# A change to a kernel

A Trainium2 kernel in raw Bass. Each change is traced through the code before it is run; then its result is given, and at the end why.

## The inputs

From the reference program:

~~~python
D_MODEL = 1024
BATCH = 1
SEQ = 256
DEPTH = 2
CHUNK = 64
CONV_CH = 512
CONV_WIDTH = 3
GLA_HEADS = 4
GLA_DK = 64
GLA_DV = 128
GLA_KW = GLA_HEADS * GLA_DK
GLA_VW = GLA_HEADS * GLA_DV
GATE_RANK = 16
GATE_NORMALIZER = 16.0
GATE_LOG_MIN = -1.0
MIX_WIDTH = CONV_CH + GLA_VW
IN_WIDTH = 3 * CONV_CH + 2 * GLA_KW + 2 * GLA_VW + GATE_RANK
IN_SPLITS = (
    CONV_CH,
    2 * CONV_CH,
    3 * CONV_CH,
    3 * CONV_CH + GLA_KW,
    3 * CONV_CH + 2 * GLA_KW,
    3 * CONV_CH + 2 * GLA_KW + GLA_VW,
    3 * CONV_CH + 2 * GLA_KW + 2 * GLA_VW,
)
D_FF = 2816
N_EXPERTS = 8
TOP_K = 2
D_FF_EXPERT = 2816
N_DENSE = (DEPTH + 1) // 2
N_MOE = DEPTH // 2
DEEPNORM_ALPHA = (2.0 * DEPTH) ** 0.25
DEEPNORM_BETA = (8.0 * DEPTH) ** -0.25
LN_EPS = 1e-5
RMS_EPS = 1e-6
N_A = DEPTH // 2
N_B = DEPTH - N_A
PLE_DIM = 256
FOX_HEADS = 16
FOX_HEAD_DIM = D_MODEL // FOX_HEADS
FOX_IN = 3 * D_MODEL + FOX_HEADS
FOX_GATE_BIAS = 3.0
MLA_HEADS = 16
QK_NOPE_DIM = 128
BLOCK_Q = 128
def setup_inputs(seed=0):
    out = dict(first_inputs(seed))
    for name, value in second_inputs(seed + 1).items():
        if name != "x":
            out[name + "_2"] = value
    return out
def setup_inputs(seed=0):
    import zlib
    import numpy as np
    out = dict(_drawn_inputs(seed))
    spreads = {}
    factors = {'gk_b': 8.0,
     'gla_norm_w': 5.828,
     'ple_b_gate_2': 8.0,
     'fox_b_f_2': 44.576,
     'mla_q_norm_2': 8.0,
     'kv_norm_2': 8.0}
    for name, (base, spread) in spreads.items():
        noise = np.random.default_rng([zlib.crc32(name.encode()), seed]).standard_normal(out[name].shape)
        drawn = base * np.exp(spread * noise) if base else spread * noise
        out[name] = __import__('jax').numpy.asarray(drawn.astype(out[name].dtype))
    for name, factor in factors.items():
        out[name] = (out[name] * factor).astype(out[name].dtype)
    return out
~~~

## The kernel

This version passes the check below. Parts that the changes do not touch are left out, as marked.

~~~python
from contextlib import ExitStack
from functools import partial
import numpy as np
import concourse.bass as bass
from concourse import mybir
F32 = mybir.dt.float32
F32R = mybir.dt.float32r
U32 = mybir.dt.uint32
ALU = mybir.AluOpType
ACT = mybir.ActivationFunctionType
AX = mybir.AxisListType
P = 128
S = 256
T = S // P
D = 1024
KD = D // P
DEPTH = 2
# ... lines 18 to 34 left out
NU = FF // FU
EXPERTS = 8
ALPHA = (2.0 * DEPTH) ** 0.25
# ... lines 38 to 54 left out
UNITS = 6
WCOLS = 512
RING = 6
WIDE_RING = 8
DOWN_RING = 4
def expert_pieces():
    order = []
    for e in range(2):
        for u in range(UNITS):
            order += [("both", e, u, q) for q in range(4)] if u == UNITS - 1 else \
                [(kind, e, u, q) for kind in ("gate", "up") for q in range(4)]
            behind = (e, u - 1) if u else ((0, UNITS - 1) if e else None)
# ... lines 67 to 71 left out
PIECES = expert_pieces()
PAIR = len(PIECES)
# ... lines 74 to 76 left out
PAIRS = 4
# ... lines 78 to 123 left out
    half = ROPE // 2
# ... lines 125 to 162 left out
        new.pool, new.acc = self.pool + e.get("pool", 0), self.acc + e.get("acc", 0)
        new.free, new.src = self.free + e.get("free", 0), self.src + e.get("src", 0)
        new.ln, new.lo = self.ln + e.get("ln", 0), self.lo + e.get("lo", 0)
        new.lin = self.lin + e.get("lin", 0)
        return new
def stages():
    plan = [("start", 0), ("ada", 0)]
    for l in range(DEPTH):
        plan += [("turned", l), ("modT", l), ("gla", l), ("trs8", "src"), ("out1", ("w_out", l)),
                 ("ln", ("mod", 2)), ("mod", 3), ("trs8", "src")]
        plan += [("ffn", "dense")] if l % 2 == 0 else [("router", 0), ("moe", 0)]
        plan += [("ln", ("mod", 5))]
        plan += [("adasum", l + 1)] if l + 1 < DEPTH else []
    for i in range(DEPTH):
        plan += [("trs8", "x")] + ([("kvdown", 0)] if i else []) + [("ffn", ("ffn1", i)), ("ln", ("half", 0))]
        plan += [("kvturn", 0), ("tr8", "x"), ("mla", 0), ("out2", ("mla", 0))] if i else \
                [("trs8", "x"), ("fox", 0), ("out1", ("fox", 0))]
# ... lines 180 to 186 stand in the diff
    tallies = [Tally()]
    for kind, _ in plan:
        tallies.append(tallies[-1].after(kind))
    steps = [(kind, arg, t, plan[max(i - 1, 0)][0]) for i, ((kind, arg), t) in enumerate(zip(plan, tallies))]
    def woven(i):
        kinds = [plan[j][0] if j < len(plan) else None for j in range(i, i + 4)]
        if kinds[0] == "ln" and kinds[1] == "trs8":
            return i + 1
        if kinds[0] == "ln" and kinds[1:3] == ["mod", "trs8"]:
# ... lines 196 to 198 left out
    MOE_AT = [kind for kind, _ in plan].index("moe")
# ... lines 200 to 202 left out
    def late_order(i):
        return plan[i][0] == "ffn" and any(plan[j][0] in ("out1", "out2") for j in (i - 3, i - 4))
# ... lines 205 to 211 left out
    with ExitStack() as ctx:
        def sb(name, cols, dt=F32, rows=P):
            return ctx.enter_context(nc.sbuf_tensor(name, [rows, cols], dt))
        def sem(name):
            return ctx.enter_context(nc.semaphore(name))
        G = ctx.enter_context(nc.psum_tensor("G", [P, 2, 512], F32))
        TB = ctx.enter_context(nc.psum_tensor("TB", [P, 2, 512], F32))
        A = ctx.enter_context(nc.psum_tensor("A", [P, 4, 512], F32))
        wide = [sb(f"wide{i}", WSLOT) for i in range(RW)]
        down = [sb(f"down{i}", DSLOT) for i in range(RD)]
        xs = sb("x_tok", T * D)
# ... lines 223 to 238 left out
        BIG = 2 * 4096
# ... lines 240 to 242 left out
        def split_tensor(name, cols, at):
# ... lines 244 to 248 left out
        packed_hi = split_tensor("packed_hi", 1024, pack_at + 4 * 1536)
        packed_lo = split_tensor("packed_lo", 1024, arena_at + 4 * 7168)
# ... lines 251 to 313 left out
        src = area(4096, T, D)
# ... lines 315 to 323 left out
        mod = area(BIG, 6, D)
# ... lines 325 to 339 left out
        moe_sum = area(BIG, T, D)
# ... lines 341 to 414 left out
        dve_step = sem("dve_step")
# ... lines 416 to 426 left out
        rows_in = sem("ada_rows_spread")
# ... lines 428 to 480 left out
        x_ready = sem("x_normed_late")
# ... lines 482 to 490 left out
        tile0_summed = sem("ffn_tile0_summed")
        moe_full = [sem(f"moe_full{j}") for j in range(WIDE_RING)]
        moe_down_full = [sem(f"moe_down_full{j}") for j in range(DOWN_RING)]
        moe_used = sem("moe_piece_used")
# ... lines 495 to 497 left out
        moe_hi = sem("moe_hidden_hi_ready")
        moe_lo = sem("moe_hidden_lo_ready")
        moe_packed = sem("moe_packed_out_ready")
        moe_scattered = sem("moe_scattered")
        moe_added = sem("moe_added")
        moe_packed_lo = sem("moe_packed_out_lo_ready")
        moe_routed = sem("moe_routing_weights_ready")
        moe_slot_sum = sem("moe_slot_weights_summed")
        moe_slot_w = sem("moe_slot_weights_ready")
        moe_back_turned = sem("moe_put_back_turned")
# ... lines 508 to 768 left out
        def _(pe):
# ... lines 770 to 1089 left out
            def run_dense(n, second_half, latent, late):
# ... lines 1091 to 1208 left out
                def tail():
# ... lines 1210 to 1257 left out
            def run_packed(n):
                def up_piece(p, kind, e, u, q, bank):
                    at = PIECE_AT[kind, e, u, q]
                    pe.wait_ge(lo_ready, n.lo + p * PAIR + at + 1)
# ... lines 1262 to 1267 left out
                    last.then_inc(moe_used, 1)
                def down_product(p, e, u, between=None):
                    pe.wait_ge(moe_lo, p * 2 * UNITS + e * UNITS + u + 1)
                    if u == 0 and p:
                        pe.wait_ge(moe_added, 2 * (2 * p + e - 1))
                    for q in range(unit_chunks(u)):
# ... lines 1274 to 1276 left out
                        pe.wait_ge(lo_ready, n.lo + p * PAIR + at + 1)
# ... lines 1278 to 1281 left out
                        last.then_inc(moe_used, 1)
# ... lines 1283 to 1298 left out
                def slot_weights(p):
# ... lines 1300 to 1304 left out
                    for e in range(2):
                        for t in range(T):
                            col = 2 * p + e
                            last = mm(bank[:, e:e + 1], pick[:, t * S + e * P:t * S + e * P + P].bitcast(F32),
# ... lines 1309 to 1320 stand in the diff
                    last.then_inc(moe_scattered, 1)
                def gather(p, j):
                    if j == 0:
                        pe.wait_ge(moe_picked, p + 1)
                        if p:
                            pe.wait_ge(moe_added, 2 * (2 * p - 1))
# ... lines 1327 to 1393 left out
            def run_all(n, i):
                def up_piece(kind, e, u, q):
                    at = PIECE_AT[kind, e, u, q]
                    pe.wait_ge(lo_ready, i * PAIR + (n.lo + at + 1))
# ... lines 1398 to 1403 left out
                    last.then_inc(moe_used, 1)
                def down_product(e, u):
                    pe.wait_ge(moe_lo, i * (2 * UNITS) + (e * UNITS + u + 1))
                    if e and u == 0:
                        pe.wait_ge(moe_added, i * 2 + 1)
                    for q in range(unit_chunks(u)):
                        at = PIECE_AT["down", e, u, q]
                        pe.wait_ge(lo_ready, i * PAIR + (n.lo + at + 1))
# ... lines 1412 to 1417 left out
                        last.then_inc(moe_used, 1)
# ... lines 1419 to 1804 left out
        def _(act):
# ... lines 1806 to 1808 left out
            def link(ins):
                step[0] += 1
                ins.then_inc(act_step, 1)
                act.wait_ge(act_step, step[0])
# ... lines 1813 to 1825 left out
            def attention(n, m, tg0, max0, fox):
                banks = bank_filled(FOX_D if fox else VH)
                for i in range(GROUPS + 5):
# ... lines 1829 to 1839 left out
                    for at, (j, t, b) in enumerate(banks):
                        if j == i - 4:
                            hi, _, bank = heads_halves(fox, t, b)
                            act.wait_ge(acc_done, n.acc + at + 1)
                            nc.scalar.activation(hi, bank, ACT.Copy).then_inc(heads_hi, 1)
# ... lines 1845 to 1862 left out
            def rounder(n, past, third_free, by_tile=False):
                def piece(j, c, q):
# ... lines 1865 to 1887 left out
                    nc.scalar.activation(to[:, :], raw, ACT.Copy).then_inc(hi_ready, 1)
                return piece
            def run_packed(n, next_piece):
                def round_piece(p, at):
# ... lines 1892 to 1894 left out
                    nc.scalar.activation(w_hi[at % RING][:, :], raw, ACT.Copy).then_inc(hi_ready, 1)
# ... lines 1896 to 1900 left out
                def turned(p, e, u):
# ... lines 1902 to 1904 left out
                    nc.scalar.activation(hth[:, 0:cols], TB[:, unit % 2, 0:cols], ACT.Copy).then_inc(moe_hi, 1)
                def back(p):
                    act.wait_ge(moe_back_turned, p + 1)
                    if p:
                        act.wait_ge(moe_scattered, 4 * p)
                    nc.scalar.activation(put_back[:, :], TB[:, 1, :], ACT.Copy) \
                        .then_inc(moe_back, 1)
                def outputs(p, e):
                    if p or e:
# ... lines 1914 to 1919 stand in the diff
                                         A[:, 0 if p else gather_bank(j), :].rearrange("p (k e s) -> p k e s", k=2, e=2),
                                         ACT.Copy) \
                        .then_inc(moe_u_hi, 1)
                def behind(p, at):
                    kind, e, u, q = PIECES[at]
                    act.wait_ge(moe_used, p * PAIR + at + 1)
# ... lines 1926 to 1948 left out
                for p in range(PAIRS):
                    for at in range(PAIR):
                        if p == 0 and at < 2:
                            continue
# ... lines 1953 to 1964 stand in the diff
                    loaded, per_pair = raw_loads(at)
                    act.wait_ge(full, i * per_pair + loaded)
                    act.wait_ge(moe_used, i * PAIR + (at + 1))
                    nc.scalar.activation(w_hi[at % RING][:, :], raw, ACT.Copy).then_inc(hi_ready, 1)
                def behind(at):
# ... lines 1970 to 1972 left out
                    act.wait_ge(moe_used, i * PAIR + (at + 1 + RING))
# ... lines 1974 to 1994 left out
            def run_dense(n, tail, late):
# ... lines 1996 to 1999 left out
                def turned(j, c):
                    act.wait_ge(t_done, c + (n.tg + 1))
                    nc.scalar.activation(hth[:, :], TB[:, (n.tg + j) % 2, :], ACT.Copy).then_inc(act_ready, 1)
# ... lines 2003 to 2046 left out
            def read_bank(g, dst, cols):
                act.wait_ge(g_done, g + 1)
                nc.scalar.activation(flat(dst), G[:, g % 2, 0:cols], ACT.Copy).then_inc(g_read, 1)
# ... lines 2050 to 2093 left out
            for index, (kind, arg, n, before) in enumerate(steps):
# ... lines 2095 to 2217 left out
                elif kind == "moe":
                    act.wait_ge(dve_ready, n.dve)
                    full = act.value_load(crowded[0:1, 0:1], min_val=0, max_val=1)
                    next_piece = dense_rounder(steps[index + 3][2])
# ... lines 2222 to 2401 left out
        def _(dve):
            V = nc.vector
            step = [0]
            def link(ins):
                step[0] += 1
                ins.then_inc(dve_step, 1)
                dve.wait_ge(dve_step, step[0])
# ... lines 2409 to 2431 left out
            def attention(n, m, g0, tg0, max0, act0, fox):
                banks = bank_filled(FOX_D if fox else VH)
                mask = con[:, CONST_COLS["open"][0]:CONST_COLS["causal"][1]]
                for i in range(GROUPS + 5):
                    if i < GROUPS:
# ... lines 2437 to 2444 left out
                        if fox:
                            V.tensor_tensor(part, bank, shut, ALU.add).then_inc(g_read, 1)
                        else:
                            V.scalar_tensor_tensor(out=part, in0=bank, scalar=float((NOPE + ROPE) ** -0.5), in1=shut,
                                                   op0=ALU.mult, op1=ALU.add).then_inc(g_read, 1)
# ... lines 2450 to 2458 left out
                    for at, (j, t, b) in enumerate(banks):
                        if j == i - 4:
                            hi, lo, bank = heads_halves(fox, t, b)
                            dve.wait_ge(heads_hi, (0 if fox else 4) + at + 1)
                            V.tensor_tensor(lo, bank, hi.bitcast(F32), ALU.subtract).then_inc(acc_free, 1)
# ... lines 2464 to 2473 left out
            def linear_rest(n, c, q, slots=range(6)):
                at = q % 2
                dve.wait_ge(hi_ready, n.lo + 4 * c + q + 1)
                V.tensor_tensor(l_lo[at][:, :], wide[(n.w + slots[c]) % RW][:, q * 1024:(q + 1) * 1024],
                                l_hi[at][:, :].bitcast(F32), ALU.subtract).then_inc(lo_ready, 1)
            def sum_rows(l, group, bank):
# ... lines 2480 to 2485 left out
                V.tensor_tensor(ada_rows[:, :], bank, mod[:, 2 * group, 0:512], ALU.add).then_inc(ada_rows_ready, 1)
# ... lines 2487 to 2497 left out
            def resters(n, units, past, by_tile=False):
                def piece(j, c, q):
# ... lines 2500 to 2509 left out
                    V.tensor_tensor(w_lo[to][:, :], raw, w_hi[to][:, :].bitcast(F32), ALU.subtract).then_inc(lo_ready, 1)
                return piece
            def source_low(t):
                dve.wait_ge(moe_src_hi, t + 1)
                V.tensor_tensor(l_lo[t][:, :], src[:, t, :], l_hi[t][:, :].bitcast(F32), ALU.subtract) \
                    .then_inc(moe_src_lo, 1)
            def route_weights(n):
# ... lines 2517 to 2525 left out
                for t in range(T):
                    last = V.tensor_tensor(route[:, t, :], route[:, t, :], scratch[:, t, :], ALU.add)
                last.then_inc(moe_routed, 1)
                dve.wait_ge(moe_routed, 1)
            def late_norm(layer, t, half):
                xt = x[:, t, :]
                if half == 0:
                    V.scalar_tensor_tensor(out=xt, in0=xt, scalar=mv[:, t, 0:1], in1=lnp[:, 0:D],
                                           op0=ALU.subtract, op1=ALU.mult).then_inc(x_centred, 1)
                else:
# ... lines 2536 to 2542 stand in the diff
                                    ALU.subtract).then_inc(lo_ready, 1)
                def product(p, e, u, up, cols):
                    unit = p * 2 * UNITS + e * UNITS + u
                    dve.wait_ge(moe_silu, unit + 1)
                    V.scalar_tensor_tensor(out=gated[:, unit % 2, 0:cols], in0=sg[:, 0:cols], scalar=slot_w[:, e:e + 1],
                                           in1=up, op0=ALU.mult, op1=ALU.mult).then_inc(moe_product, 1)
                def turned(p, e, u):
# ... lines 2550 to 2552 left out
                    V.tensor_tensor(htl[:, 0:cols], TB[:, unit % 2, 0:cols], hth[:, 0:cols].bitcast(F32),
                                    ALU.subtract).then_inc(moe_lo, 1)
                def add(p, e, t, bank):
                    first = p == 0 and e == 0
                    dve.wait_ge(moe_scattered, 2 * (2 * p + e) + t + 1)
                    acc = A[:, bank:bank + 2, :].rearrange("p h c -> p (h c)")
                    if first:
                        V.tensor_copy(moe_sum[:, t, :], acc).then_inc(moe_added, 1)
                    else:
                        V.tensor_tensor(moe_sum[:, t, :], moe_sum[:, t, :], acc, ALU.add).then_inc(moe_added, 1)
# ... lines 2563 to 2573 left out
                    V.tensor_copy(slot_w, G[:, 0, 0:2] if p else TB[:, 1, 0:2]).then_inc(moe_slot_w, 1)
                    dve.wait_ge(moe_slot_w, p + 1)
                def output_low(p, e):
# ... lines 2577 to 2582 stand in the diff
                                  A[:, 1 if p else gather_bank(j) + 1, :].rearrange("p (k e s) -> p k e s", k=2, e=2)) \
                        .then_inc(moe_u_lo, 1)
                def behind(p, at):
                    kind, e, u, q = PIECES[at]
                    dve.wait_ge(moe_used, p * PAIR + at + 1)
                    if kind == "gate" and q == 3 and unit_before(e, u):
                        turned(p, *unit_before(e, u))
                    if kind == "up" and q == 1 and u in (1, 2) and (p or e):
                        add(*((p, 0) if e else (p - 1, 1)), u - 1, 0 if e else 2)
# ... lines 2592 to 2599 left out
                    if kind == "both" and q == 3:
                        product(p, e, u, G[:, 1, FU:2 * FU], FU)
                        if e and p < PAIRS - 1:
                            gathered(p + 1, 0)
                            slot_weights(p + 1)
                    if kind == "down" and e == 1 and u == UNITS - 2:
                        if q == 1:
                            turned(p, 1, UNITS - 1)
                        if q < 3 and p < PAIRS - 1:
                            gathered(p + 1, q + 1)
# ... lines 2610 to 2616 stand in the diff
                rest(0, 1)
                gathered(0, 2)
                gathered(0, 3)
                for at in (2, 3):
                    rest(0, at)
                route_weights(steps[MOE_AT - 1][2])
                for p in range(PAIRS):
                    for at in range(PAIR):
                        if p == 0 and at < 4:
                            continue
                        if p or at >= RING:
                            behind(p - 1 if at < RING else p, (at - RING) % PAIR)
# ... lines 2629 to 2644 stand in the diff
                    V.tensor_tensor(w_lo[at % RING][:, :], raw_piece(n, at)[0], w_hi[at % RING][:, :].bitcast(F32),
                                    ALU.subtract).then_inc(lo_ready, 1)
                def product(e, u, at, cols):
                    dve.wait_ge(moe_silu, i * (2 * UNITS) + (e * UNITS + u + 1))
                    for t in range(T):
                        last = V.scalar_tensor_tensor(out=gated[:, t, 0:cols], in0=gated[:, t, 0:cols],
                                                      scalar=route[:, t, bass.ds(i * 2 + e, 1)], in1=G[:, t, at:at + cols],
                                                      op0=ALU.mult, op1=ALU.mult)
                    last.then_inc(moe_product, 1)
# ... lines 2654 to 2659 left out
                def behind(at):
# ... lines 2661 to 2663 left out
                    dve.wait_ge(moe_used, i * PAIR + (at + 1 + RING))
# ... lines 2665 to 2671 left out
                    if ends and u == UNITS - 1:
                        for t in range(T):
                            acc = A[:, 2 * t:2 * t + 2, :].rearrange("p h c -> p (h c)")
                            last = V.tensor_tensor(moe_sum[:, t, :], moe_sum[:, t, :], acc, ALU.add)
                        last.then_inc(moe_added, 1)
                        dve.wait_ge(moe_added, i * 2 + (e + 1))
                for at in range(PAIR):
                    if at >= RING:
                        behind(at - RING)
# ... lines 2681 to 2687 stand in the diff
                    V.tensor_tensor(hid[:, 0, t, :], sgt[:, t, :], G[:, t, FU:2 * FU], ALU.mult).then_inc(g_read, 1)
                def turned(j, c):
                    dve.wait_ge(act_ready, c * 3 + (n.act + 3))
                    V.tensor_tensor(htl[:, :], TB[:, (n.tg + j) % 2, :], hth[:, :].bitcast(F32), ALU.subtract) \
                        .then_inc(t_evac, 1)
                def turned_tile(t):
# ... lines 2694 to 2699 left out
                    V.tensor_tensor(lo, TB[:, tg % 2, :].rearrange("p (f s) -> p f s", f=2)[at], hi.bitcast(F32),
                                    ALU.subtract).then_inc(t_evac, 1)
                def add_row(j, c, group):
# ... lines 2703 to 2710 left out
                    V.scalar_tensor_tensor(out=sums, in0=row_slot[group][:, :], scalar=condT[:, bass.ds(c - 2, 1)], in1=sums,
                                           op0=ALU.mult, op1=ALU.add).then_inc(row_added, 1)
                def step(j, c):
# ... lines 2714 to 2724 stand in the diff
                        if dense:
                            for part in range(4):
# ... lines 2727 to 2771 left out
            def ple_rest(n, p):
                hi, lo = ple_tiles(p)
                dve.wait_ge(hi_ready, n.lo + p + 1)
                V.tensor_tensor(lo[:, :], wide[(n.w + p // 4) % RW][:, p % 4 * 1024:(p % 4 + 1) * 1024], hi[:, :].bitcast(F32),
                                ALU.subtract).then_inc(lo_ready, 1)
            def ple_gate(n, c, t):
                dve.wait_ge(g_done, n.g + 2 * c + t + 1)
                V.tensor_tensor(gt[:, t, c * 512:(c + 1) * 512], ple_bank(n, c, t), bgate[:, c * 512:(c + 1) * 512],
                                ALU.add).then_inc(g_read, 1)
            def lower_half(kind, n, i, groups, before=None):
                hi, lo = (v[:, :].rearrange("p (k s) -> p k s", k=4 * groups) for v in (uh, ul))
                t, j = turn_order(i, groups, before)
                at = (slice(None), slice(4 * j, 4 * j + 4), slice(t * P, (t + 1) * P))
                if before == "gla" and i < T:
                    hi, lo = halfhv, halflv
                    at = (slice(None), slice(None), slice(t * P, (t + 1) * P))
                dve.wait_ge(act_ready, n.act + i + 1)
                V.tensor_tensor(lo[at], TB[:, (n.tg + i) % 2, :].rearrange("p (k s) -> p k s", k=4),
                                hi[at].bitcast(F32), ALU.subtract).then_inc(t_evac, 1)
            def modulate_turned(l):
# ... lines 2792 to 2794 left out
                V.tensor_scalar(mod_cols[:, 2:4], rows[:, 2:4], 1.0, None, ALU.add).then_inc(ada_cols, 1)
# ... lines 2796 to 2798 left out
                def times_plus(k):
                    V.tensor_scalar(whole[:, k, :].rearrange("p (t s) -> p t s", t=T),
                                    A[:, k // 4:4:2, k % 4 * P:(k % 4 + 1) * P],
                                    mod_cols[:, 2 + k // 4, k % 4:k % 4 + 1], mod_cols[:, k // 4, k % 4:k % 4 + 1],
                                    ALU.mult, ALU.add).then_inc(mod_done, 1)
# ... lines 2804 to 2815 left out
            def fold(n):
                dve.wait_ge(s_ln, 32 * (n.ln + 1))
                dve.wait_ge(rows_in, 32 * (2 * (n.ln // 2) + 2))
                link(V.scalar_tensor_tensor(out=area(D, D), in0=mod[:, 4, :], scalar=1.0, in1=lnp[:, D:2 * D],
                                            op0=ALU.add, op1=ALU.mult))
                V.tensor_tensor(mod[:, 3, :], mod[:, 3, :], area(D, D), ALU.add).then_inc(norm_folded, 1)
                V.scalar_tensor_tensor(out=mod[:, 4, :], in0=mod[:, 4, :], scalar=1.0, in1=lnp[:, 0:D],
                                       op0=ALU.add, op1=ALU.mult).then_inc(norm_folded, 1)
            def folded(n, t, row):
                dve.wait_ge(norm_folded, 2 * (n.ln // 2 + 1))
# ... lines 2826 to 2828 left out
                V.scalar_tensor_tensor(out=src[:, t, :], in0=src[:, t, :], scalar=rstd[:, t, 0:1], in1=mod[:, row, :],
                                       op0=ALU.mult, op1=ALU.add).then_inc(src_ready, 2)
            def residual(arg, n, before, t):
                how, which = arg
                if before in ("ffn", "moe") and how == "mod":
                    dve.wait_ge(x_ready, T * (n.ln // 2 + 1))
                acc = A[:, 2 * t:2 * t + 2, :].rearrange("p h c -> p (h c)")
                if before == "moe":
                    acc = moe_sum[:, t, :]
                xt = x[:, t, :]
                if before == "ffn":
                    dve.wait_ge(*((down_used, n.d) if t else (tile0_summed, n.d // NU)))
                if how in ("mod", "gate"):
                    delta = src[:, t, :] if how == "mod" else gt[:, t, :]
                    if how == "mod":
                        dve.wait_ge(rows_in, 32 * (2 * (n.ln // 2) + which // 2))
                        link(V.scalar_tensor_tensor(out=delta, in0=mod[:, which, :], scalar=1.0, in1=acc,
                                                    op0=ALU.add, op1=ALU.mult))
                    else:
                        if t:
                            ple_gate(steps[index - 1][2], 1, 1)
                        dve.wait_ge(act_ready, n.act - 1 + t)
                        link(V.tensor_tensor(delta, gt[:, t, :], acc, ALU.mult))
                    link(V.scalar_tensor_tensor(out=xt, in0=xt, scalar=ALPHA, in1=delta, op0=ALU.mult, op1=ALU.add))
                elif how == "half":
                    link(V.scalar_tensor_tensor(out=xt, in0=xt, scalar=2.0 * ALPHA, in1=acc, op0=ALU.mult,
# ... lines 2855 to 2860 stand in the diff
                link(last)
                link(V.bn_aggr(mv[:, t, :], stats[:, t].rearrange("p c s -> p (c s)")))
                V.tensor_scalar(ve[:, t, 0:1], mv[:, t, 1:2], (4.0 if arg[0] == "half" else 1.0) * LN_EPS, None,
                                ALU.add).then_inc(dve_ready, 1)
            def normalize(n, t):
                xt = x[:, t, :]
                link(V.scalar_tensor_tensor(out=xt, in0=xt, scalar=mv[:, t, 0:1], in1=lnp[:, 0:D],
                                            op0=ALU.subtract, op1=ALU.mult))
# ... lines 2869 to 2879 stand in the diff
                    dve.wait_ge(acc_free, n.free)
                    add(0)
# ... lines 2882 to 2888 stand in the diff
                    normalize(n, 0)
                else:
# ... lines 2891 to 2906 stand in the diff
                if row is None:
                    normalize(n, 1)
                else:
                    folded(n, 1, row)
                if by_tile:
                    early_rest(behind, 1)
                if before == "ple":
                    early_rest(behind, 0)
# ... lines 2915 to 2917 left out
                dve.wait_ge(src_ready, n.src + 2 * step)
# ... lines 2919 to 2938 left out
            for index, (kind, arg, n, before) in enumerate(steps):
                if kind == "start":
                    V.memset(one, 1.0).then_inc(one_ready, 1)
                elif kind in ("ada", "adasum"):
                    dve.wait_ge(gla_low_hi, arg + 1)
                    V.tensor_tensor(low_lo[:, :], low_raw, low_hi[:, :].bitcast(F32), ALU.subtract).then_inc(gla_low_lo, 1)
# ... lines 2945 to 2953 left out
                elif kind == "gla":
# ... lines 2955 to 2988 left out
                    def mean_square(t):
                        dve.wait_ge(gla_squares, T * arg + t + 1)
                        V.tensor_scalar(ve[:, t, 0:HEADS], ssq[:, t, 0:HEADS], 1.0 / DV, RMS_EPS,
                                        ALU.mult, ALU.add).then_inc(dve_ready, 1)
# ... lines 2993 to 3064 left out
                    def out_rest(p):
# ... lines 3066 to 3069 left out
                        V.tensor_tensor(lo[:, :], wide[(out.w + c) % RW][:, q * 1024:(q + 1) * 1024], hi[:, :].bitcast(F32),
                                        ALU.subtract).then_inc(lo_ready, 1)
# ... lines 3072 to 3102 left out
                elif kind == "ln":
                    for t in range(T):
                        if before != "ffn":
                            dve.wait_ge(acc_done, n.acc - 1 + t)
                        residual(arg, n, before, t)
# ... lines 3108 to 3110 left out
                        dve.wait_ge(s_ln, 32 * (n.ln + 1))
                        normalize(n, t)
                        if t == 0 and index + 1 < len(plan) and plan[index + 1][0] == "adasum":
                            sum_rows(plan[index + 1][1], 0, G[:, 0, :])
# ... lines 3115 to 3121 stand in the diff
                    next_rest = resters(steps[index + 3][2], NU, 0, True)
# ... lines 3123 to 3129 stand in the diff
                        V.memset(moe_sum, 0.0).then_inc(moe_cleared, 1)
                        dve.wait_ge(moe_cleared, 1)
                        for part in range(4):
                            late_norm(1, part // 2, part % 2)
                        with dve.Fori(0, PAIRS) as i:
                            run_all(n, i)
                        for q in range(4):
                            next_rest(0, 0, q)
                        norm(lambda t: None)
                elif kind in ("out1", "out2") and arg[0] != "w_out":
                    chunks = 2 if kind == "out1" else 4
                    for p in range(2, 4 * chunks):
# ... lines 3142 to 3144 left out
                        V.tensor_tensor(lo[:, :], wide[(n.w + c) % RW][:, q * 1024:(q + 1) * 1024], hi[:, :].bitcast(F32),
                                        ALU.subtract).then_inc(lo_ready, 1)
                elif kind == "trs8":
                    groups = 2
                    if index not in tied and before != "gla":
                        for i in range(T * groups):
                            if i == (0 if before == "kvdown" else groups):
                                early_rest(index, 0)
                                if before == "kvdown":
                                    early_rest(index, 1)
                            lower_half(kind, n, i, groups, before)
# ... lines 3156 to 3161 stand in the diff
                    V.tensor_copy(small[:, 144:160], G[:, (n.g + 1) % 2, 0:T * EXPERTS]).then_inc(g_read, 1)
                    dve.wait_ge(g_read, n.g + 2)
                    V.max(top8[:, 0, :], logit[:, 0, :])
                    link(V.max(top8[:, 1, :], logit[:, 1, :]))
                    V.tensor_tensor(gap, top8[:, :, 1], top8[:, :, 0], ALU.subtract).then_inc(dve_ready, 1)
# ... lines 3167 to 3170 left out
                        last = V.tensor_scalar(rtmp[:, t, :], C("experts"), idxf[:, t, 1:2], None, ALU.is_equal)
                    link(last)
                    for t in range(T):
# ... lines 3174 to 3180 stand in the diff
                        dve.wait_ge(g_done, g + 1)
                        link(V.tensor_tensor(slotid[:, t, :], G[:, g % 2, 0:EXPERTS], member[:, t, :], ALU.mult))
                        if t:
                            link(V.tensor_reduce(fullest, G[:, g % 2, EXPERTS:2 * EXPERTS], AX.X, ALU.max))
                        link(V.tensor_scalar(slotid[:, t, :], slotid[:, t, :], -1.0, None, ALU.add))
                        V.tensor_copy(nmax[0:1, 0:1], G[0:1, g % 2, 0:1]).then_inc(g_read, 1)
                    V.tensor_scalar(crowded[:, :], fullest, float(P), None, ALU.is_gt).then_inc(dve_ready, 1)
                elif kind == "fox":
# ... lines 3189 to 3221 left out
                    V.tensor_tensor(fgate_lo[:, :], fgate_raw, fgate_hi[:, :].bitcast(F32), ALU.subtract).then_inc(gate_lo_ready, 1)
# ... lines 3223 to 3250 left out
                elif kind == "ple":
# ... lines 3252 to 3257 left out
                    if index + 3 == KV_AT:
                        for half in range(2):
                            dve.wait_ge(kv_hi_ready, half + 1)
                            cols = slice(half * 4 * KV_COLS, (half + 1) * 4 * KV_COLS)
                            V.tensor_tensor(kv_lo[half][:, :], wide[(n.w + 2) % RW][:, cols], kv_hi[:, cols].bitcast(F32),
                                            ALU.subtract).then_inc(kv_lo_ready, 1)
# ... lines 3264 to 3284 left out
~~~

## The check

Each version is built for the chip and then run in the instruction-level simulator with its race detector on. The run must end, and the outputs must be finite and agree with the reference within bounds. A version can fail by a data race, a semaphore race, a deadlock, NaN or inf, wrong values, a read of memory that it has not written, or a refusal by the build. The simulator fills memory that was never written with NaN and refuses most reads of bytes that still belong to an earlier tile.

## Change 1, to the kernel above

~~~diff
--- before.py
+++ after.py
@@ -180,7 +180,7 @@
         plan += [("ln", ("plain", 0)), ("trs8", "x"), ("ffn", ("ffn2", i)), ("ln", ("half", 0)),
                  ("trs8", "x"), ("ple", i), ("ln", ("gate", 0))]
     return plan
-CLOCK_FILL = {9: (0, 2, 0), 20: (2, 9, 0), 24: (3, 0, 0),
+CLOCK_FILL = {9: (0, 2, 0), 20: (0, 9, 0), 24: (3, 0, 0),
               27: (1, 1, 0), 31: (0, 0, 0), 34: (1, 0, 0), 37: (0, 1, 0), 46: (0, 0, 0), 49: (1, 0, 0)}
 def build(nc, I, out):
     plan = stages()
@@ -1309,12 +1309,14 @@
                                       route[:, t, col:col + 1], t == 0, t == 1)
                     last.then_inc(moe_slot_sum, 1)
                 def scatter(p, e, t, bank):
-                    pe.wait_ge(moe_packed, 2 * p + e + 1)
-                    pe.wait_ge(moe_packed_lo, 2 * p + e + 1)
+                    if (p, e) != (PAIRS - 1, 1):
+                        pe.wait_ge(moe_packed_lo, 2 * p + e + 1)
                     if t and bank == 2 * e:
                         pe.wait_ge(moe_added, 2 * (2 * p + e) + 1)
                     for half in range(2):
                         cols = slice(half * 512, half * 512 + 512)
+                        if (p, e) == (PAIRS - 1, 1):
+                            pe.wait_ge(moe_packed_lo, 2 * PAIRS + half)
                         back = put_back[:, e * S + t * P:e * S + t * P + P]
                         mm(A[:, bank + half, :], back, packed_hi[:, cols], True, False)
                         last = mm(A[:, bank + half, :], back, packed_lo[:, cols], False, True)
@@ -1914,6 +1916,9 @@
                         act.wait_ge(moe_scattered, 2 * (2 * p + e))
                     nc.scalar.activation(packed_hi[:, :], A[:, 2 * e:2 * e + 2, :].rearrange("p h c -> p (h c)"), ACT.Copy) \
                         .then_inc(moe_packed, 1)
+                def output_half(half):
+                    cols = slice(half * 512, (half + 1) * 512)
+                    nc.scalar.activation(packed_hi[:, cols], A[:, 2 + half, :], ACT.Copy).then_inc(moe_packed, 1)
                 def gathered(p, j):
                     act.wait_ge(moe_gathered, 8 * p + 2 * j + 1)
                     nc.scalar.activation(uh[:, :].rearrange("p (e k s) -> p k e s", e=2, k=KD)[:, 2 * j:2 * j + 2],
@@ -1953,12 +1958,14 @@
                         if p or at >= RING:
                             behind(p - 1 if at < RING else p, (at - RING) % PAIR)
                         round_piece(p, at)
-                for at in range(PAIR - RING, PAIR):
-                    if at == PAIR - 1:
-                        for q in range(3):
-                            next_piece(0, 0, q)
+                for at in range(PAIR - RING, PAIR - 1):
                     behind(PAIRS - 1, at)
-                next_piece(0, 0, 3)
+                act.wait_ge(moe_scattered, 4 * PAIRS - 2)
+                act.wait_ge(moe_used, PAIRS * PAIR)
+                for half in range(2):
+                    output_half(half)
+                for q in range(4):
+                    next_piece(0, 0, q)
             def run_all(n, i):
                 def round_piece(at):
                     raw, full, _, _ = raw_piece(n, at)
@@ -2536,7 +2543,7 @@
                     dve.wait_ge(x_centred, T * layer + t + 1)
                     V.scalar_tensor_tensor(out=xt, in0=xt, scalar=rstd[:, t, 0:1], in1=lnp[:, D:2 * D],
                                            op0=ALU.mult, op1=ALU.add).then_inc(x_ready, 1)
-            def run_packed(n, next_rest, norm):
+            def run_packed(n, next_rest, norm, sums_so_far):
                 def rest(p, at):
                     dve.wait_ge(hi_ready, n.lo + p * PAIR + at + 1)
                     V.tensor_tensor(w_lo[at % RING][:, :], raw_piece(n, at)[0], w_hi[at % RING][:, :].bitcast(F32),
@@ -2577,6 +2584,11 @@
                     dve.wait_ge(moe_packed, 2 * p + e + 1)
                     V.tensor_tensor(packed_lo[:, :], A[:, 2 * e:2 * e + 2, :].rearrange("p h c -> p (h c)"),
                                     packed_hi[:, :].bitcast(F32), ALU.subtract).then_inc(moe_packed_lo, 1)
+                def output_low_half(half):
+                    dve.wait_ge(moe_packed, 2 * PAIRS + half)
+                    cols = slice(half * 512, (half + 1) * 512)
+                    V.tensor_tensor(packed_lo[:, cols], A[:, 2 + half, :], packed_hi[:, cols].bitcast(F32), ALU.subtract) \
+                        .then_inc(moe_packed_lo, 1)
                 def gathered(p, j):
                     dve.wait_ge(moe_gathered, 8 * p + 2 * j + 2)
                     V.tensor_copy(ul[:, :].rearrange("p (e k s) -> p k e s", e=2, k=KD)[:, 2 * j:2 * j + 2],
@@ -2610,7 +2622,6 @@
                     if kind == "down" and u == UNITS - 1 and q == 1:
                         output_low(p, e)
                 picks(0)
-                source_low(1)
                 rest(0, 0)
                 gathered(0, 0)
                 gathered(0, 1)
@@ -2629,16 +2640,16 @@
                         rest(p, at)
                         if p == 0 and at == RING - 1:
                             slot_weights(0)
-                for at in range(PAIR - RING, PAIR):
-                    if at == PAIR - 1:
-                        for q in range(3):
-                            next_rest(0, 0, q)
+                for at in range(PAIR - RING, PAIR - 1):
                     behind(PAIRS - 1, at)
-                next_rest(0, 0, 3)
-                def last_add(t):
-                    add(PAIRS - 1, 1, t, 2 - 2 * t)
-                    dve.wait_ge(moe_added, 4 * PAIRS - 1 + t)
-                norm(last_add)
+                dve.wait_ge(moe_added, 4 * PAIRS - 2)
+                for t in range(T):
+                    residual(*sums_so_far, "moe", t)
+                for half in range(2):
+                    output_low_half(half)
+                for q in range(4):
+                    next_rest(0, 0, q)
+                norm(lambda t: None, True)
             def run_all(n, i):
                 def rest(at):
                     dve.wait_ge(hi_ready, i * PAIR + (n.lo + at + 1))
@@ -2681,7 +2692,7 @@
                     rest(at)
                 for at in range(PAIR - RING, PAIR):
                     behind(at)
-            def run_dense(n, tail, after_first, dense, late):
+            def run_dense(n, tail, after_first, dense, late, products_first):
                 piece = resters(n, NU, 0, True)
                 def product(c, t, behind=0):
                     dve.wait_ge(act_ready, c * 3 + (n.act + t + 1 + behind))
@@ -2714,11 +2725,14 @@
                     if j == 0:
                         if not late:
                             product(c, 0)
+                        if products_first:
+                            product(c, 1)
                         piece(1, c + 1, 0)
                         piece(1, c + 1, 1)
                         if late:
                             product(c, 0)
-                        product(c, 1)
+                        if not products_first:
+                            product(c, 1)
                         turned(j, c)
                         if after_first:
                             after_first()
@@ -2855,6 +2869,12 @@
                                                 op1=ALU.add))
                 else:
                     link(V.scalar_tensor_tensor(out=xt, in0=xt, scalar=ALPHA, in1=acc, op0=ALU.mult, op1=ALU.add))
+            def add_last(arg, n, before, t):
+                dve.wait_ge(moe_scattered, 4 * PAIRS - 1 + t)
+                acc = A[:, 2 - 2 * t:4 - 2 * t, :].rearrange("p h c -> p (h c)")
+                link(V.scalar_tensor_tensor(out=src[:, t, :], in0=mod[:, arg[1], :], scalar=1.0, in1=acc,
+                                            op0=ALU.add, op1=ALU.mult))
+                link(V.tensor_tensor(x[:, t, :], x[:, t, :], src[:, t, :], ALU.add))
             def moments(arg, t):
                 for half in range(2):
                     last = V.bn_stats(stats[:, t, half, :], x[:, t, half * 512:(half + 1) * 512])
@@ -2869,11 +2889,12 @@
                 dve.wait_ge(pool_ready, n.pool + t + 1)
                 V.scalar_tensor_tensor(out=xt, in0=xt, scalar=rstd[:, t, 0:1], in1=lnp[:, D:2 * D],
                                        op0=ALU.mult, op1=ALU.add).then_inc(src_ready, 1)
-            def woven_norm(index, arg, n, before, add=None):
+            def woven_norm(index, arg, n, before, add=None, packed=False):
                 behind = woven(index)
                 trs = steps[behind][2]
                 row = plan[index + 1][1] if behind == index + 2 else None
                 by_tile = before in ("out1", "out2")
+                rows_late = plan[behind + 1][0] == "router"
                 if row is not None:
                     fold(n)
                 if before == "moe":
@@ -2882,7 +2903,7 @@
                 elif before != "ffn":
                     dve.wait_ge(acc_done, n.acc - 1)
                 step = 1 if row is None else 2
-                residual(arg, n, before, 0)
+                (add_last if packed else residual)(arg, n, before, 0)
                 moments(arg, 0)
                 dve.wait_ge(s_ln, 32 * (n.ln + 1))
                 if row is None:
@@ -2891,16 +2912,17 @@
                     folded(n, 0, row)
                 if by_tile:
                     early_rest(behind, 0)
-                    lower_half("trs8", trs, 0, 2)
-                    lower_half("trs8", trs, 1, 2)
+                    if not rows_late:
+                        lower_half("trs8", trs, 0, 2)
+                        lower_half("trs8", trs, 1, 2)
                     dve.wait_ge(acc_done, n.acc)
                 if before == "moe":
                     add(1)
                 if before == "ple":
                     dve.wait_ge(acc_done, n.acc)
-                residual(arg, n, before, 1)
+                (add_last if packed else residual)(arg, n, before, 1)
                 V.tensor_copy(nmax[0:1, 0:1], mv[0:1, 0, 0:1]).then_inc(acc_free, 1)
-                if not by_tile:
+                if not by_tile or rows_late:
                     lower_half("trs8", trs, 0, 2)
                     lower_half("trs8", trs, 1, 2)
                 moments(arg, 1)
@@ -3115,7 +3137,7 @@
                     dve.wait_ge(src_ready, n.src + 2)
                 elif kind == "ffn":
                     run_dense(n, partial(early_rest, index + 2) if split_in_tail(index) else None, partial(latent, steps[KV_AT][2]) if index == KV_AT + 1 else None,
-                              arg == "dense", late_order(index))
+                              arg == "dense", late_order(index), index == MOE_AT + 3)
                 elif kind == "moe":
                     dve.wait_ge(dve_ready, n.dve)
                     full = dve.value_load(crowded[0:1, 0:1], min_val=0, max_val=1)
@@ -3123,7 +3145,7 @@
                     norm = partial(woven_norm, index + 1, steps[index + 1][1], steps[index + 1][2], "moe")
                     linked = step[0]
                     with dve.If(full == 0):
-                        run_packed(n, next_rest, norm)
+                        run_packed(n, next_rest, norm, (steps[index + 1][1], steps[index + 1][2]))
                     step[0] = linked
                     with dve.Else():
                         route_weights(steps[index - 1][2])
@@ -3156,6 +3178,8 @@
                         if before != "kvdown":
                             early_rest(index, 1)
                 elif kind == "router":
+                    for t in range(T):
+                        source_low(t)
                     dve.wait_ge(g_done, n.g + 1)
                     V.tensor_copy(logit_T, G[0:EXPERTS, n.g % 2, 0:S]).then_inc(g_read, 1)
                     dve.wait_ge(g_done, n.g + 2)
@@ -3174,7 +3198,6 @@
                         last = V.scalar_tensor_tensor(out=member[:, t, :], in0=C("experts"), scalar=idxf[:, t, 0:1],
                                                       in1=rtmp[:, t, :], op0=ALU.is_equal, op1=ALU.add)
                     last.then_inc(dve_ready, 1)
-                    source_low(0)
                     dve.wait_ge(dve_ready, n.dve + 2)
                     for t in range(T):
                         g = n.g + 2 + t
~~~

### Trace

1. The diff in order.
 - CLOCK_FILL[20] goes from (2, 9, 0) to (0, 9, 0).
 - PE `scatter` drops the `moe_packed` wait. For (3,1) it waits per half on `moe_packed_lo`.
 - ACT gains `output_half`, and its packed tail is rewritten.
 - DVE gains `output_low_half`, and `source_low(1)` leaves `run_packed`. The packed tail runs `residual` early and drops the last two `add` calls.
 - `run_dense` gains `products_first`.
 - `add_last` is new, and `woven_norm` gains `packed` and `rows_late`.
 - The call sites pass the new arguments.
 - The router runs both `source_low(t)` first.

2. CLOCK_FILL. Counting the plan gives start 0, out1 17, ln 18, mod 19, trs8 20, router 21, moe 22, ln 23, trs8 24, ffn 25. Entry 20 is the transpose before the router, and its first count becomes 0, a value that entry 9 also has. The use of the counts is left out. Shorter filling carries no visible increment.

3. Scatter without `moe_packed`, for (p,e) other than (3,1). DVE `output_low` executes `dve.wait_ge(moe_packed, 2 * p + e + 1)` before its read and its `moe_packed_lo` increment. Reaching `moe_packed_lo` 2p+e+1 therefore implies that ACT wrote `packed_hi`. The dropped wait was redundant.

4. Counts for (3,1). Before it, `moe_packed` and `moe_packed_lo` are each 7.
 - ACT raises `moe_packed` to 8 and 9.
 - DVE waits 2*PAIRS+half = 8, 9 and raises `moe_packed_lo` to 8, 9.
 - PE waits 8 for half 0 and 9 for half 1.
 - With 22 chunks in 6 units the last unit has 2 chunks, so piece PAIR-1 is down, u=5, q=1, exactly the one whose `behind` called `outputs`/`output_low`. Dropping it leaves no eighth increment of the old kind, so nothing is doubled.

5. Banks for (3,1). ACT reads A bank 2, then bank 3. DVE reads bank 2 once `moe_packed` is 8, while ACT may be on bank 3, which is a different bank. The tile 0 scatter overwrites bank 2 after `moe_packed_lo` 8, when both have read it, and bank 3 after 9. The Trainium skill's PSUM page warns that two engines in one bank and quadrant at once raise an error. These accesses never share a bank at once.

6. Is `packed_hi` overwritten while scatter (3,0) reads it? ACT waits `moe_scattered` 4*4-2 = 14, the same as the old 2*(2*3+1) = 14. It also waits `moe_used` PAIRS*PAIR, so the down accumulation is complete. `packed_lo` inherits both through `moe_packed`.

7. Tile 1 of (3,1) goes to banks 0 and 1. In `scatter`, `t and bank == 2 * e` is 0 == 2, false, so no wait for 15 is met, and 15 is no longer reached. The readers of banks 0 and 1 were the adds of (3,0), numbers 13 and 14. DVE now waits `moe_added` 14 before `output_low_half`, so `moe_packed_lo` 8 covers them. Other printed waits in the packed path, `2 * (2 * p + e - 1)`, peak at 12. The smaller total starves no printed wait.

8. Early `residual` in the packed tail. The adds of (3,0) are issued behind up q=1, u=1 and 2 of e=1, so 14 is reached. The `x_ready` need is T*(3//2+1) = 4. The packed calls of `late_norm` are left out, but they must precede this ln in the passing code, whose old `norm` made the same demand after the same loop. `rows_in` needs 32*(2+2) = 128, which `fold` of ln 18 already needed: 32*(2*1+2) = 128. `mod` row 5 sits at 8192+5120, clear of `moe_sum` in rows 0 and 1.

9. Arithmetic. First x = ALPHA*x + (1+m)*moe_sum, then `add_last` adds (1+m)*acc. The sum equals the old result. `add_last` waits `moe_scattered` 15 for banks 2:4 and 16 for banks 0:2, matching tiles 0 and 1. Each dependent operation is in `link`, including the rewrite of `src`. `norm(lambda t: None, True)` maps onto `add` and `packed`.

10. Does the earlier `src` write hit a live tile? `src` spans arena columns 4096 to 6144; `packed_lo` starts at 7168. PE's last down piece may still be reading `hth` and `htl`, whose addresses are left out. No printed line shows an overlap.

11. Could moving `next_piece` and `next_rest` close a cycle? ACT needs scatter (3,0) and all down products first, and neither uses the next ffn's pieces. DVE then needs `moe_packed` 8 and 9, already issued by ACT, and PE's scatter needs only DVE's halves. ACT's later rounding precedes DVE's rests. The chain is acyclic on the printed lines.

12. `rows_late` applies to ln 18 only among the by-tile cases followed by a router. Two TB transposes fit in TB's two banks without eviction, so delaying `lower_half` 0 and 1 past `residual` 1 holds neither. The tile 1 out1 products depend on rests already issued. `behind + 1` exists for every woven ln.

13. `products_first` is true at index 25 = MOE_AT+3. `late_order(25)` looks at 22 and 21, moe and router, so it is false, and `product(c, 1)` runs exactly once. It waits for `act_ready` c*3+n.act+2, which concerns unit c, whereas the delayed pieces belong to c+1. PE needs no c+1 piece to finish unit c's up products.

14. Router: `source_low(0)` and `(1)` wait `moe_src_hi` 1 and 2 before `logit_T` is copied. If ACT made its high halves only after the router's `dve_ready`, this would hang. ACT's placement is left out, and the printed lines show no such order. `src` was finished in ln 18, so both reads have written data. `l_lo` reuse is ordered through ACT's matching `l_hi` write as far as shown. In the Else branch `moe_src_lo` ends one higher, with no printed wait affected.

15. Weighing. The packed split, its counts and its banks close. The riskiest new access is the overwrite of bank 2 by the last scatter while halves are still being packed, closed by `pe.wait_ge(moe_packed_lo, 2 * PAIRS + half)`. What remains is the unseen place of ACT's `moe_src_hi` increments and the unseen arena neighbours of `src`. The forecast is a pass.

Verdict before the run: it passes the check (chance of passing: 77 in 100).

### Result

The version failed with a data race.

~~~text
RaceCondition: Single-core race (core 0)
READ(x_tok) without proper synchronization with prior op WRITE(x_tok) which is DVE instruction #1253, but this READ is only synchronized with DVE instructions through #1250.
Prior Instruction I-23312 : DVE TensorScalarPtr wait:S[ffn_tile0_summed]>=2 out=[dt.float32@x_tok_set:[[2048, 128], [1, 1024]]] in=[dt.float32@x_tok_set:[[2048, 128], [1, 1024]], 2.8284271247461903, dt.float32@A_set:[[2048, 128], [1, 1024]]] op0=AluOpType.mult reverse0=False op1=AluOpType.add reverse1=False apply_transpose=False is_tensor_scalar_addr=False is_scalar_tensor_tensor=True is_tensor_tensor_scan=False negate_second_output=False  update:S[dve_step]++1
Current Instruction I-23314 : DVE BNStats wait:S[dve_step]>=67 out=[dt.float32@small_set:[[296, 128], [1, 6]]] in=[dt.float32@x_tok_set:[[2048, 128], [1, 512]]] 
~~~

## Trying a fix

The message says that the DVE BNStats after the `residual` that waits `ffn_tile0_summed` >= 2 waits only `dve_step` >= 67, and that this does not cover the `x_tok` write, #1253. `link` counts in Python: `step[0] = linked` rewinds after the packed body, so both branches must raise `dve_step` equally. `else` still links four times in `residual`. The packed body now links four times in its early `residual` calls and four more in `add_last`. At run time `dve_step` is thus four ahead, and 67 is met four links early. The `link` calls in `add_last` set it off. The repair tried here keeps both ordered waits per tile without raising `dve_step`. `moe_added`, which now stops at 14, can count them; padding the other branch would add instructions.

~~~diff
--- before.py
+++ after.py
@@ -2873,7 +2873,9 @@
                 dve.wait_ge(moe_scattered, 4 * PAIRS - 1 + t)
                 acc = A[:, 2 - 2 * t:4 - 2 * t, :].rearrange("p h c -> p (h c)")
-                link(V.scalar_tensor_tensor(out=src[:, t, :], in0=mod[:, arg[1], :], scalar=1.0, in1=acc,
-                                            op0=ALU.add, op1=ALU.mult))
-                link(V.tensor_tensor(x[:, t, :], x[:, t, :], src[:, t, :], ALU.add))
+                V.scalar_tensor_tensor(out=src[:, t, :], in0=mod[:, arg[1], :], scalar=1.0, in1=acc,
+                                       op0=ALU.add, op1=ALU.mult).then_inc(moe_added, 1)
+                dve.wait_ge(moe_added, 4 * PAIRS - 1 + 2 * t)
+                V.tensor_tensor(x[:, t, :], x[:, t, :], src[:, t, :], ALU.add).then_inc(moe_added, 1)
+                dve.wait_ge(moe_added, 4 * PAIRS + 2 * t)
             def moments(arg, t):
                 for half in range(2):
~~~

Both branches now raise `dve_step` equally, so every later `link` waits for its own instruction. `moe_added` runs 15, 16 for tile 0 and 17, 18 for tile 1, each waited for before the dependent read. Printed packed waits of PE on it peak at 12, and the extra increments follow those counted in DVE order. The failing run already got past the expert stage, so a left-out wait is a small risk; a later hidden fault is the larger one. Chance of passing: 88 in 100.

The patched version passed the check.

The pass bears out the unequal counts; the patched version was not run on a chip. The patch cures the fault: each wait of `add_last` stays, counted on `moe_added`, and no part of the change is given up. The forecast's "peak at 12" is false: `2 * (2 * p + e) + 1` in `scatter` gives 13 for (3,0), tile 1, likely in bank 0 as its add is. That is still below 15.

## Why change 1 failed

The rule that decides the case: a count kept in Python across a runtime branch holds only if both arms raise the semaphore equally, because `step[0] = linked` rewinds it and later code continues from the `dve.Else()` total. Before the change, the last two `add` calls of the packed arm counted on `moe_added`, so its `norm` made the same `link` calls as the other arm's.

A chip is exposed too (not run): the Trainium skill's VectorE page says the DRAIN does not make a same-engine read-after-write safe, with stale scalar operands and tile tails measured. `bn_aggr` reading the statistics just written has lost its effective wait.

The trace in hindsight. Step 9's "Each dependent operation is in `link`" holds inside the packed arm, where the Python count still equals the semaphore. It stopped there, without asking what the four added links do to the waits after the branch. No step visited `linked = step[0]` and `step[0] = linked`, printed as context around the changed `run_packed(...)` call. Counting links per branch there would have shown the difference.

Step 8 examined `x_ready`, `rows_in` and the buffers of the early `residual`, but not its increments of `dve_step`. Step 15 is false where it says that the packed split and "its counts" close: it named the bank 2 overwrite as the riskiest access, and left out the shared counter. Step 7's "peak at 12" leaves out the same wait for 13 in `scatter`; since 14 is reached, its conclusion that no printed wait is starved holds. The counts of steps 4 and 6 hold.

To carry over. When a change moves or adds calls inside one arm of a runtime If/Else, count, in each arm, the increments of every semaphore that code after the branch waits on with one count for both arms. Unequal totals can let a later wait pass too early, or leave it never met, when the run takes the arm that the count does not fit.
